# A change to a kernel

A Trainium2 kernel in Tile. Each change is traced through the code before it is run; then its result is given, and at the end why.

## The inputs

From the reference program:

~~~python
D_MODEL = 1024
BATCH = 1
SEQ = 1024
DEPTH = 1
MIX_WIDTH = D_MODEL
HG_WIDTH = MIX_WIDTH // 2
HG_HEAD_DIM = 128
HG_HEADS = HG_WIDTH // HG_HEAD_DIM
GL_WIDTH = MIX_WIDTH - HG_WIDTH
GL_HEADS = 4
GL_DV = GL_WIDTH // GL_HEADS
GL_DK = GL_DV // 2
GL_QK = GL_HEADS * GL_DK
GATE_RANK = 16
GATE_TAU = 16.0
CHUNK = 16
N_GROUPS = 8
EXPERTS_PER_GROUP = 8
N_EXPERTS = N_GROUPS * EXPERTS_PER_GROUP
TOP_K = 2
D_EXPERT = D_MODEL // 2
MOE_BLOCK = 128
DEEPNORM_ALPHA = (2.0 * DEPTH) ** 0.25
DEEPNORM_BETA = (8.0 * DEPTH) ** -0.25
LN_EPS = 1e-5
IN_SPLITS = (HG_WIDTH, HG_WIDTH, HG_WIDTH, HG_WIDTH, GL_QK, GL_QK, GL_WIDTH, GATE_RANK, GL_WIDTH)
IN_COLS = sum(IN_SPLITS)
kernel_name = 'hymba_hgrn2_gla_hmoe_deepnorm'
_drawn_inputs = setup_inputs
def setup_inputs(seed: int = 0) -> dict:
    key = jax.random.key(seed)
    ks = jax.random.split(key, 20)
    L = DEPTH
    f32 = jnp.float32
    def nrm(k, shape, scale):
        return jax.random.normal(k, shape, f32) * scale
    col_scale = jnp.concatenate([jnp.full((n,), DEEPNORM_BETA if i in (2, 6) else 1.0, f32)
                                 for i, n in enumerate(IN_SPLITS)])
    return {
        'x': nrm(ks[0], (BATCH, SEQ, D_MODEL), 1.0),
        'w_in': nrm(ks[1], (L, D_MODEL, IN_COLS), D_MODEL ** -0.5) * col_scale,
        'w_a2': nrm(ks[2], (L, GATE_RANK, GL_QK), GATE_RANK ** -0.5),
        'b_a': nrm(ks[3], (L, GL_QK), 0.1),
        'lb_logits': nrm(ks[4], (L + 1, HG_WIDTH), 0.5),
        'norm_h': 1.0 + nrm(ks[5], (L, HG_WIDTH), 0.02),
        'norm_g': 1.0 + nrm(ks[6], (L, GL_WIDTH), 0.02),
        'w_out': nrm(ks[7], (L, MIX_WIDTH, D_MODEL), MIX_WIDTH ** -0.5 * DEEPNORM_BETA),
        'ln1_g': 1.0 + nrm(ks[8], (L, D_MODEL), 0.02),
        'ln1_b': nrm(ks[9], (L, D_MODEL), 0.02),
        'w_group_router': nrm(ks[10], (L, D_MODEL, N_GROUPS), D_MODEL ** -0.5),
        'w_expert_router': nrm(ks[11], (L, D_MODEL, N_EXPERTS), D_MODEL ** -0.5),
        'w_gate': nrm(ks[12], (L, N_EXPERTS, D_MODEL, D_EXPERT), D_MODEL ** -0.5 * DEEPNORM_BETA),
        'w_up': nrm(ks[13], (L, N_EXPERTS, D_MODEL, D_EXPERT), D_MODEL ** -0.5 * DEEPNORM_BETA),
        'w_down': nrm(ks[14], (L, N_EXPERTS, D_EXPERT, D_MODEL), D_EXPERT ** -0.5 * DEEPNORM_BETA),
        'ln2_g': 1.0 + nrm(ks[15], (L, D_MODEL), 0.02),
        'ln2_b': nrm(ks[16], (L, D_MODEL), 0.02),
    }
def setup_inputs(seed=0):
    import zlib
    import numpy as np
    out = dict(_drawn_inputs(seed))
    spreads = {}
    factors = {'w_a2': 2.684,
     'b_a': 6.441,
     'norm_h': 8.0,
     'norm_g': 8.0,
     'ln1_g': 2.947,
     'ln1_b': 2.803,
     'ln2_g': 2.863,
     'ln2_b': 2.858}
    for name, (base, spread) in spreads.items():
        noise = np.random.default_rng([zlib.crc32(name.encode()), seed]).standard_normal(out[name].shape)
        drawn = base * np.exp(spread * noise) if base else spread * noise
        out[name] = __import__('jax').numpy.asarray(drawn.astype(out[name].dtype))
    for name, factor in factors.items():
        out[name] = (out[name] * factor).astype(out[name].dtype)
    return out
~~~

## The kernel

This version passes the check below. Parts that the changes do not touch are left out, as marked.

~~~python
from contextlib import ExitStack
import numpy as np
import concourse.bass as bass
import concourse.tile as tile
from concourse import mybir
from concourse._compat import with_exitstack
F32 = mybir.dt.float32
F32R = mybir.dt.float32r
BF = mybir.dt.bfloat16
I32 = mybir.dt.int32
AF = mybir.ActivationFunctionType
OP = mybir.AluOpType
AX = mybir.AxisListType
PSUM = bass.MemoryType.PSUM
T = 1024
D = 1024
NT = T // 128
KT = D // 128
NH = 8
NE = 64
FF = 512
CAP = 64
OVB = 128
NOV = 80
ALPHA = 2.0 ** 0.25
EPS = 1e-5
BIG = 4096.0
# ... lines 28 to 46 left out
def mixer_moe_kernel(ctx: ExitStack, tc: tile.TileContext, x_in, xT_in, wf_in, wv_in, wvg_in, wa2_in,
# ... lines 48 to 50 left out
    V, S, G, PE = nc.vector, nc.scalar, nc.gpsimd, nc.tensor
    cpool = ctx.enter_context(tc.tile_pool(name="consts", bufs=1))
    voap = ctx.enter_context(tc.tile_pool(name="voa", bufs=1))
    dram = ctx.enter_context(tc.tile_pool(name="dram", bufs=1, space=bass.MemoryType.DRAM))
    cst = cpool.tile([128, C_MSK], F32, name="cst")
    cols = cpool.tile([128, 66], F32, name="cols")
    ident = cst[:, C_ID:C_ID + 128]
    VOA = voap.tile([128, NT, NH, 128], F32, name="VOA")
    x1d = dram.tile([T, D], F32, name="x1d")
    yd = dram.tile([2 * T, D], F32, name="yd")
    lb = cpool.tile([128, 4], F32, name="lb")
    oml = cpool.tile([128, 4], F32, name="oml")
    def rstd_of(pool, var, n, nm):
        pad = dict(padded_shape=[128, 2 * NT])
        ve = pool.tile([128, n], F32, name=nm + "ve", **pad)
        V.tensor_scalar(ve, var, EPS, None, op0=OP.add)
        y = pool.tile([128, n], F32, name=nm + "y", **pad)
        t = pool.tile([128, n], F32, name=nm + "t", **pad)
        V.tensor_scalar(t.bitcast(I32), ve.bitcast(I32), 1, None, op0=OP.logical_shift_right)
# ... lines 70 to 75 left out
    def after(a, b, reason, kind=mybir.DependencyClass.Sync):
        tc.add_manual_dep(a.ins, b.ins.name, mybir.DependencyInfo(kind, mybir.DependencyReason.DATA), reason=reason)
    def order(a, b, reason):
        after(a, b, reason, mybir.DependencyClass.NoSync)
    xpool = tc.alloc_tile_pool(name="xT", bufs=1, side="right")
    xh = xpool.tile([128, KT, T], F32R, name="xh")
    xl = xpool.tile([128, KT, T], F32R, name="xl")
    psA = ExitStack()
    ps_tr = psA.enter_context(tc.tile_pool(name="ps_tr", bufs=3, space=PSUM))
    ps_ou = psA.enter_context(tc.tile_pool(name="ps_ou", bufs=3, space=PSUM))
    ps_proj = psA.enter_context(tc.tile_pool(name="ps_proj", bufs=2, space=PSUM))
    ps_sc = ps_tr
    gl = ExitStack()
    mc = gl.enter_context(tc.tile_pool(name="mixc", bufs=1))
    pers = gl.enter_context(tc.tile_pool(name="pers", bufs=1))
    g1 = gl.enter_context(tc.tile_pool(name="gla1", bufs=1))
    g2 = gl.enter_context(tc.tile_pool(name="gla2", bufs=2))
    small = gl.enter_context(tc.tile_pool(name="small", bufs=2))
    wst = tc.alloc_tile_pool(name="wst", bufs=2, side="right")
    wa2 = mc.tile([128, 256], F32, name="wa2")
    gaT = mc.tile([128, 256], F32, name="gaT")
    gahl = mc.tile([128, KT, 32], F32R, name="gahl")
    msk0 = mc.tile([128, 32], F32, name="msk0")
    mski = mc.tile([128, 160], I32, name="mski")
    zt = g2.tile([128, 512], F32, name="vt", bufs=2)[:, 0:256].bitcast(BF)
    V.memset(zt, 0.0)
    S.activation(zt[:, 0:1], zt[:, 0:1], AF.Sigmoid)
    zp = ps_tr.tile([128, 512], F32, name="trp")
    Kb = [pers.tile([128, T], F32, name=f"Kb{i}") for i in range(2)]
    Qb = [pers.tile([128, T], F32, name=f"Qb{i}") for i in range(2)]
    Ab = [pers.tile([128, NT, 128], F32, name=f"Ab{i}") for i in range(2)]
    Sg = [pers.tile([128, 256], F32, name=f"Sg{i}") for i in range(2)]
    ones = pers.tile([128, 128], F32, name="ones")
    queue, wts, late = [], {}, []
    done, count, cur, limit = [0], [0], [None], [0]
    def weights(i, parts=2):
# ... lines 112 to 114 left out
        hi = wst.tile([128, KT, 128], F32R, name="wh")
        lo = wst.tile([128, KT, 128], F32R, name="wl")
        m = KT // parts
        wts[i] = hi, lo
        for j in range(parts):
            ks = slice(j * m, j * m + m)
            raw = wst.tile([128, m, 128], F32, name="wr", bufs=1)
# ... lines 122 to 124 left out
    def block(i):
# ... lines 126 to 128 left out
        for n in range(2):
            ps = ps_proj.tile([128, 512], F32, name="pp")[:hi.shape[-1]]
# ... lines 131 to 139 left out
    def step():
# ... lines 141 to 153 left out
        return True
    def fill(n):
        end = count[0] + n
        while count[0] < end and step():
            pass
    def need(i):
        while done[0] <= i and step():
            pass
        while late:
            late.pop(0)[1]()
    def to_rows(h):
        def evac(ps, ts):
            vt = g2.tile([128, 512], F32, name="vt", bufs=2)
            S.copy(vt, ps)
            def turn():
                tp = ps_tr.tile([128, 4, 128], F32, name="trp")
                for i in range(4):
                    PE.transpose(tp[:, i], vt[:, i * 128:(i + 1) * 128], ident)
                V.tensor_copy(VOA[:, ts.start // 128:ts.stop // 128, h], tp)
            late.append((count[0] + 28, turn))
        return evac
    def gated(h):
        def evac(ps, ts):
            S.activation(ps, ps, AF.Silu)
            o = VOA[:, ts.start // 128:ts.stop // 128, h]
            V.tensor_tensor(o, o, ps.rearrange("p (a b) -> p a b", b=128), OP.mult)
        return evac
    def low_rank(ps, ts):
        for g in range(2):
            r = ts.start // 8 + 32 * g
            S.copy(gaT[r:r + 32], ps[:, g * 256:g * 256 + 256])
    kq = {}
    def k_tile(u):
        kq[u] = [g2.tile([128, T], F32, name=n) for n in ("k", "q")]
    def k_of(u):
        def evac(ps, ts):
            if ts.start == 0:
                k_tile(u)
            if u < 4:
                S.activation(kq[u][0][:, ts], ps, AF.Sigmoid)
            else:
                S.copy(kq[u][0][:, ts], ps)
        return evac
    def q_of(u):
        return lambda ps, ts: S.mul(kq[u][1][:, ts], ps, 128.0 ** -0.5 if u < 4 else 64.0 ** -0.5)
    at = {}
    def put(name, src, evac):
        at[name] = len(queue)
        queue.append((src, evac))
    def put_kq(u):
        f = 2 * u
        put(f"k{u}", wf_in[f], k_of(u))
        put(f"q{u}", wf_in[f + 1], q_of(u))
    def put_v(h):
        put(f"v{h}", (wv_in[h // 2] if h < 6 else wvg_in)[:, :, 128 * (h % 2):128 * (h % 2) + 128], to_rows(h))
    def put_gate(h):
        put(f"g{h}", wf_in[12 + h], gated(h))
# ... lines 211 to 225 left out
    def first_blocks():
        homes = ((g2, "osb"), (g2, "d"), (g2, "osb"), (g2, "d"), (g1, "KLt"), (g1, "QI"), (g2, "k"), (g2, "q"))
        xr = [pool.tile([128, KT, 128], F32, name=name) for pool, name in homes]
        raw = [g1.tile([128, KT, 128], F32, name=n) for n in ("lg", "P")]
        for i in range(2):
            wts[i] = [wst.tile([128, KT, 128], F32R, name=n) for n in ("wh", "wl")]
        def ks(i, parts=2):
            return slice(i * KT // parts, (i + 1) * KT // parts)
        def load_x(E, q, i, parts=2):
            E.dma_start(xr[q][:, ks(i, parts)], xT_in[q][:, ks(i, parts)])
        def load_w(E, w, i):
            E.dma_start(raw[w][:, ks(i)], queue[w][0][:, ks(i)])
        def split_w(w, i):
            hi, lo = wts[w]
            S.copy(hi[:, ks(i)], raw[w][:, ks(i)])
            V.tensor_tensor(lo[:, ks(i)], raw[w][:, ks(i)], hi[:, ks(i)], OP.subtract)
        def upper(q, i, parts, copy):
            return copy(xh[:, ks(i, parts), q * 128:q * 128 + 128], xr[q][:, ks(i, parts)])
        def lower(q, i, parts):
            ts = slice(q * 128, q * 128 + 128)
            return V.tensor_tensor(xl[:, ks(i, parts), ts], xr[q][:, ks(i, parts)], xh[:, ks(i, parts), ts], OP.subtract)
        Y = nc.sync
        load_w(S, 0, 0)
# ... lines 249 to 270 left out
        banks = [[ps_proj.tile([128, 512], F32, name="pp") for _ in range(2)] for _ in range(2)]
        def products(n, w, k, own, cs=slice(0, 512)):
            hi, lo = wts[w]
            ts = slice(n * 512 + cs.start, n * 512 + cs.stop)
            if own:
                PE.matmul(banks[n][w][:, cs], hi[:, k], xh[:, k, ts], start=(k == 0 and cs.start == 0), stop=False)
                PE.matmul(banks[n][w][:, cs], lo[:, k], xh[:, k, ts], start=False, stop=False)
            else:
                PE.matmul(banks[n][w], hi[:, k], xl[:, k, ts], start=False, stop=(k == KT - 1))
                if k == KT - 1:
                    queue[w][1](banks[n][w], ts)
        for h in range(2):
            for k in range(KT)[ks(0)]:
                products(0, 0, k, True, slice(256 * h, 256 * h + 256))
        for own in (True, False):
            for i in range(2):
                for w in range(own and i == 0, 2):
                    for k in range(KT)[ks(i)]:
                        products(0, w, k, own)
        for w in range(2):
            for own in (True, False):
                for k in range(KT):
                    products(1, w, k, own)
        done[0] = 2
        weights(2)
    def setup():
        ac = g1.tile([128, 512], F32, name="acc")
        mskf, gar = ac[:, 0:160], ac[:, 256:384].rearrange("p (k n) -> p k n", n=16)
        nc.sync.dma_start(mskf, const_in[:, C_MSK:])
        nc.sync.dma_start(gar, wvg_in[:, :, 256:272])
        nc.sync.dma_start(wa2, wa2_in)
        sm = small.tile([128, 4], F32, name="sm", bufs=1)
        e0 = small.tile([128, 4], F32, name="e0", bufs=1)
        e1 = small.tile([128, 4], F32, name="e1", bufs=1)
# ... lines 305 to 323 left out
    def prepare(u):
        k, q = kq[u]
        lg = g1.tile([128, T], F32, name="lg")
        P = g1.tile([128, T], F32, name="P")
        ready[u] = q, k, lg, P
        if u < 4:
            V.tensor_scalar(k, k, oml[:, u:u + 1], lb[:, u:u + 1], op0=OP.mult, op1=OP.add)
            S.activation(lg, k, AF.Ln)
            yield
            V.tensor_scalar(k, k, -1.0, 1.0, op0=OP.mult, op1=OP.add)
        else:
            p = u - 4
            ba = cols[:, 8 + p:9 + p]
            e = g2.tile([128, T], F32, name="d")
            for n in range(4):
                ts = slice(n * 256, (n + 1) * 256)
                zp_ = ps_proj.tile([128, 256], F32, name="pp")
                r = slice(32 * n, 32 * n + 32)
                PE.matmul(zp_, wa2[r, p * 128:(p + 1) * 128], gaT[r], start=True, stop=True)
                S.activation(e[:, ts], zp_, AF.Abs, bias=ba)
                V.tensor_scalar(lg[:, ts], zp_, ba, 0.0, op0=OP.add, op1=OP.min)
            yield
            S.activation(e, e, AF.Exp, scale=-1.0)
            S.activation(e, e, AF.Ln, bias=1.0)
            G.tensor_tensor(lg, lg, e, OP.subtract)
        yield
        for c in range(NT):
            cs = slice(c * 128, (c + 1) * 128)
            V.tensor_tensor_scan(P[:, cs], ones, lg[:, cs], 0.0, OP.mult, OP.add)
            if c % 2:
                yield
    def gla(u, n_0, n_lv, n_ch, before, during):
        h0, nh, sc = (u, 1, 1.0) if u < 4 else (2 * u - 4, 2, 1.0 / 16.0)
        q, k, lg, P = ready.pop(u)
        dk = 128 // nh
        W = nh * 128
        rows = [slice(hh * dk, (hh + 1) * dk) for hh in range(nh)]
        Pc = P.rearrange("p (c i) -> p c i", i=128)
        A = Ab
        KLt = g1.tile([128, NT, 128], F32, name="KLt")
        acc = g1.tile([128, nh, NT, 32], F32, name="acc", padded_shape=[128, 2, NT, 32])
# ... lines 365 to 367 left out
        def second(a, li):
            return a.rearrange("p c (n two h) -> p c n two h", two=2, h=1 << li)[:, :, :, 1] if li else a
        def masked(sps, li):
            for hh in range(nh):
                if li == 0:
                    V.tensor_tensor(acc[:, hh], sps[hh], msk0[:, None, :].to_broadcast([128, NT, 32]), OP.mult)
                else:
                    m = second(mski[:, None, 32 * li:32 * li + 32], li)
                    V.copy_predicated(second(acc[:, hh], li), m.to_broadcast([128, NT, 16 >> li, 1 << li]),
                                      sps[hh].rearrange("p c (n h) -> p c n h", h=1 << li))
        def banks(shape):
            n = shape[0] * shape[1]
            return [(ps_sc.tile([128, 512], F32, name="trp") if hh == 0 else ps_ou.tile([128, 512], F32, name="ou"))
                    [:, :n].rearrange("p (c t) -> p c t", c=shape[0]) for hh in range(nh)]
        made = {}
        def level(li):
# ... lines 384 to 388 left out
            if li == 0:
                lo_ = lg.rearrange("p (b two) -> p b two", two=2)[:, :, 1]
                e = g2.tile([128, T], F32, name="d")
# ... lines 392 to 398 left out
            else:
                nb = T // (2 * h)
                e = g2.tile([128, T], F32, name="d")
# ... lines 402 to 405 left out
                kp = V.tensor_tensor(Kv[:, :, 0], kv[:, :, 0], ev[:, :, 0], OP.mult)
                if li == 1 and carried:
                    order(kp, carried[-1], "the state of the unit in front goes first")
                G.tensor_tensor(ev[:, :, 1], Pv[:, :, 1], ref, OP.subtract)
# ... lines 410 to 412 left out
        def scores(li, Kt, Qt):
            if li < 5:
                sp = banks([NT, 16 if li else 32])
                for c in range(NT):
                    for hh in range(nh):
                        for j in range(4):
                            o = c * 128 + 32 * j
                            PE.matmul(sp[hh][32 * j:32 * j + 32, c], Kt[rows[hh], o:o + 32],
                                      second(Qt[rows[hh], None, o:o + 32], li)[:, 0], start=True, stop=True)
                masked(sp, li)
                if li == 4:
                    for hh in range(nh):
                        for j in range(4):
                            d_ = slice(32 * j, 32 * j + 32)
                            (G.tensor_copy if hh == 0 else S.copy)(A[hh][d_, :, d_], acc[d_, hh])
            elif li == 5:
                sp = banks([4, 32])
                for c in range(NT):
                    for hh in range(nh):
                        for b in range(2):
                            o = c * 128 + 64 * b
                            u_ = 64 * b + 32 * (c % 2)
                            PE.matmul(sp[hh][u_:u_ + 32, c // 2], Kt[rows[hh], o:o + 32],
                                      Qt[rows[hh], o + 32:o + 64], start=True, stop=True)
                for hh in range(nh):
                    for b in range(2):
# ... lines 439 to 441 left out
            elif nh == 1:
                sp = ps_sc.tile([128, 4, 64], F32, name="trp")
                for c in range(NT):
                    o = c * 128
                    u_ = 64 * (c % 2)
                    PE.matmul(sp[u_:u_ + 64, c // 2], Kt[:, o:o + 64], Qt[:, o + 64:o + 128], start=True, stop=True)
                for e in range(2):
                    S.copy(A[0][0:64, e::2, 64:128], sp[64 * e:64 * e + 64])
            else:
                sp = banks([NT, 64])
                for c in range(NT):
                    o = c * 128
                    for hh in range(nh):
                        PE.matmul(sp[hh][rows[hh], c], Kt[rows[hh], o:o + 64], Qt[rows[hh], o + 64:o + 128], start=True,
                                  stop=True)
                for hh in range(nh):
                    S.copy(A[hh][0:64, :, 64:128], sp[hh][rows[hh]])
        QI = g1.tile([128, T], F32, name="QI")
        gdec = small.tile([128, NT], F32, name="gdec")
        dd = {}
        def decayed_q():
            S.activation(QI, P, AF.Exp, scale=sc)
            order(V.tensor_copy(gdec, QI.rearrange("p (c i) -> p c i", i=128)[:, :, 127]), made[5], "scores go first")
            order(V.tensor_tensor(QI, q, QI, OP.mult), made[5], "scores go first")
        def decayed_k():
            d = dd[0] = g1.tile([128, T], F32, name="lg")
            G.tensor_tensor(d.rearrange("p (c i) -> p c i", i=128), Pc[:, :, 127:128].to_broadcast([128, NT, 128]),
                            Pc, OP.subtract)
            S.activation(d, d, AF.Exp, scale=sc)
            order(V.tensor_tensor(d, k, d, OP.mult), made[3], "scores go first")
        def turn_k(half):
            tp = ps_tr.tile([128, 4, 128], F32, name="trp")
            for i in range(4):
                c = half * 4 + i
                PE.transpose(tp[:, i], dd[0][:, c * 128:(c + 1) * 128], ident)
            S.copy(KLt[:, half * 4:half * 4 + 4], tp)
        kqs = {0: level(0)}
        fill(n_0)
        for li in range(7):
            if li < 6:
# ... lines 482 to 493 left out
        osb = [g2.tile([128, NT, 128], F32, name="osb") for _ in range(nh)]
        ssq2 = small.tile([128, 2, NT], F32, name="ssq")[:, :nh]
# ... lines 496 to 501 left out
        def state(c, up):
# ... lines 503 to 506 left out
            for hh in range(nh):
                r = slice(hh * dk, (hh + 1) * dk)
                w = slice(hh * 128, (hh + 1) * 128)
                if c == 0:
                    V.tensor_copy(Sn[r, w], up[r])
# ... lines 512 to 514 left out
        state(0, ps_ou.tile([128, 512], F32, name="ou")[:, 256:384])
        for c in range(NT):
            cs = slice(c * 128, (c + 1) * 128)
            ou = ps_ou.tile([128, 512], F32, name="ou")
            op = ou[:, :W]
            if c:
                PE.matmul(op, QI[:, cs], states[c - 1][:, :W], start=True, stop=False)
            for hh in range(nh):
                PE.matmul(op[:, hh * 128:(hh + 1) * 128], A[hh][:, c], VOA[:, c, h0 + hh], start=(c == 0),
# ... lines 524 to 526 left out
            for hh in range(nh):
                w = slice(hh * 128, (hh + 1) * 128)
                junk = small.tile([128, 128], BF, name="junk")
                S.activation(junk, op[:, w], AF.Square, accum_out=ssq[hh][:, c:c + 1])
                V.tensor_copy(osb[hh][:, c], op[:, w])
            next(steps, None)
            fill(n_ch)
        for _ in steps:
            pass
        def norm():
            sq = ssq2.rearrange("p h c -> p (h c)")
            V.tensor_scalar(sq, sq, 1.0 / 128, None, op0=OP.mult)
            rs = rstd_of(small, sq, nh * NT, "n").rearrange("p (h c) -> p h c", h=nh)
            for hh in range(nh):
                V.tensor_tensor(osb[hh], osb[hh], rs[:, hh, :, None].to_broadcast([128, NT, 128]), OP.mult)
        turns = [norm]
        for hh in range(nh):
            def turn(half, hh=hh):
                gain = cols[:, 10 + h0 + hh:11 + h0 + hh]
                tp = ps_tr.tile([128, 4, 128], F32, name="trp")
                for i in range(4):
                    PE.transpose(tp[:, i], osb[hh][:, half * 4 + i], ident)
                V.tensor_scalar(VOA[:, half * 4:half * 4 + 4, h0 + hh], tp, gain, None, op0=OP.mult)
            turns += [lambda half=half, turn=turn: turn(half) for half in range(2)]
        return turns
    def mixer():
        limit[0] = at["g6"]
        for i in range(12):
            PE.matmul(zp, zt[:, 0:128], zt, start=True, stop=True)
        first_blocks()
        setup()
# ... lines 558 to 568 left out
    tb = ctx.enter_context(tc.tile_pool(name="tables", bufs=1, reuse_waits="tile"))
    rank = tb.tile([128, NT, 2], F32, name="rank")
    gatev = tb.tile([128, NT, 2], F32, name="gatev")
    oh12 = tb.tile([128, 2, NT, NE], BF, name="oh12")
    oh1, oh2 = oh12[:, 0], oh12[:, 1]
    msum = tb.tile([128, NE], F32, name="msum")
    trib = tb.tile([128, 128], BF, name="trib")
    oneb = tb.tile([128, 128], BF, name="oneb")
# ... lines 577 to 581 left out
    gidx = tb.tile([128, NE // 2], I32, name="gidx")
    oidx = tb.tile([128, NE // 2], I32, name="oidx")
    tokf = tb.tile([128, NE // 2], F32, name="tokf")
    gcol = tb.tile([128, NE // 2], F32, name="gcol")
    b1 = ExitStack()
    woh, wol = {}, {}
    def load_wout(k, raws, bufs=None):
        for c in range(0, D, 512):
            cs = slice(c, c + 512)
            raw = raws.tile([128, 512], F32, name="raw", bufs=bufs)
            nc.sync.dma_start(raw, wout_in[k * 128:(k + 1) * 128, cs])
            S.copy(woh[k][:, cs], raw)
            V.tensor_tensor(wol[k][:, cs], raw, woh[k][:, cs], OP.subtract)
    W1N, W2N = 4, 4
    w2p = ctx.enter_context(tc.tile_pool(name="w2", bufs=W2N, reuse_waits="tile"))
    for k in range(0, KT, 2):
        wt = w2p.tile([128, 2, 2, D], F32R, name="w2u")
        for j in range(2):
            woh[k + j], wol[k + j] = wt[:, j, 0], wt[:, j, 1]
    ohp = b1.enter_context(tc.tile_pool(name="ohp", bufs=2, reuse_waits="tile"))
    def split(t, half):
        ot = VOA[:, t, 4 * half:4 * half + 4].rearrange("p h d -> p (h d)")
        oh = ohp.tile([128, 512], F32R, name="oh")
        ol = ohp.tile([128, 512], F32R, name="ol")
        S.copy(oh, ot)
        G.tensor_tensor(ol, ot, oh, OP.subtract)
        return oh, ol
    with tc.tile_pool(name="wor", bufs=4, reuse_waits="tile") as wor:
        for k in range(4):
            load_wout(k, wor)
        early = [split(t, 0) for t in range(2)]
    fill(1000)
    psA.close()
    wst.release()
    xpool.release()
    rp = b1.enter_context(tc.tile_pool(name="rp", bufs=2, reuse_waits="tile"))
    sp2 = b1.enter_context(tc.tile_pool(name="sp2", bufs=2, reuse_waits="tile"))
    wr = rp.tile([128, KT, 72], F32, name="wr", bufs=1)
    S.dma_start(wr, wr_in)
    w1p = ctx.enter_context(tc.tile_pool(name="w1", bufs=W1N, side="right", reuse_waits="tile"))
    preR = tc.alloc_tile_pool(name="preR", bufs=1, side="right", reuse_waits="tile")
    rows = preR.tile([128, 4, 2, 512], F32, name="w3u")
# ... lines 624 to 626 left out
    for e in range(0, NE, 2):
        units += [(w_, e + (b ^ (e // 2 % 2))) for w_ in (wg_in, wu_in, wd_in) for b in range(2)]
    NU = 6 * npair
    utile = {}
    def load_unit(i):
        if i >= NU:
            return None
        src, e = units[i]
        shape = [128, 4, D] if src is wd_in else [128, KT, FF]
        if i in (4, 5, 14):
            t = (preL if i == 5 else preR).tile(shape, F32, name="w3u")
        else:
            r = (i if i < 4 else i - 2 if i < 14 else i - 3) % (W1N + W2N)
            t = (w1p if r < W1N else w2p).tile(shape, F32, name="w1u" if r < W1N else "w2u")
        sv = src[e].rearrange("(p c) n -> p c n", c=4 if src is wd_in else KT)
        utile[i] = t
        if i < NU - NSPL:
            return nc.sync.dma_start(t, sv)
        if i % 2 == 0:
            pend.append((t, sv))
            return None
        for a_, b_ in ((0, 2), (2, 3), (3, 4)) if i == NU - 1 else ((0, 2), (2, 4)) if src is wd_in else ((0, 4), (4, KT)):
            for t_, s_ in (pend[-1], (t, sv)):
                d = nc.sync.dma_start(t_[:, a_:b_], s_[:, a_:b_])
        return d
    def load_after(i):
        if i not in (5, 14):
            load_unit(i + W1N + W2N + (2 if i < 5 else 1 if i < 14 else 0))
    pend = []
    NSPL = 12
    psB = ExitStack()
    ps_h = psB.enter_context(tc.tile_pool(name="ps_h", bufs=4, space=PSUM))
    ps_xt = psB.enter_context(tc.tile_pool(name="ps_xt", bufs=2, space=PSUM))
    ps_l = psB.enter_context(tc.tile_pool(name="ps_l", bufs=1, space=PSUM))
    ps_t = psB.enter_context(tc.tile_pool(name="ps_t", bufs=1, space=PSUM))
    tabp = ps_t.tile([128, NE], F32, name="tabp")
    def router(t):
        lt = lgt.pop(t)
        el = lt[:, 8:72].rearrange("p (g e) -> p g e", g=8)
        tl = lambda n, w, d=F32: sp2.tile([128, w], d, name=n)
# ... lines 667 to 671 left out
        sel = sp2.tile([128, 8, 8], F32, name="sel")
# ... lines 673 to 677 left out
        rtop[t] = V.tensor_tensor(oh12[:, :, t], expert[:, None, :].to_broadcast([128, 2, NE]),
                                  ei[:, 0:2, None].to_broadcast([128, 2, NE]), OP.is_equal)
        m = sp2.tile([128, NE], BF, name="m", bufs=3)
        msb = sp2.tile([128, NE], BF, name="msb", bufs=3)
# ... lines 682 to 686 left out
        enc = sp2.tile([128, 2], F32, name="enc", bufs=3)
# ... lines 688 to 710 left out
    def ranks(t, E=V):
        m, msb, enc = mt.pop(t)
        R = ps_l.tile([128, NE], F32, name="lp")
        PE.matmul(R, oneb, msb, start=True, stop=False)
        PE.matmul(R, trib, m, start=False, stop=True)
        rhs = sp2.tile([128, 2, 2, 2, 32], F32, name="rhs", bufs=1)
        ov = oh12[:, :, t].rearrange("p j (a b) -> p j b a", b=2)
        wide = lambda a: a[:, :, None, None].to_broadcast([128, 2, 2, 32])
        own = t == NT - 1
        if own:
            E.tensor_tensor(rhs[:, :, :, 0], ov, wide(enc), OP.mult)
        ops = []
        for j, oh in enumerate((oh1, oh2)):
            jk = sp2.tile([128, NE], BF, name="jk")
            ops.append(V.scalar_tensor_tensor(jk, oh[:, t], 1.0, R, op0=OP.mult, op1=OP.mult,
                                              accum_out=rank[:, t, j:j + 1]))
        if not own:
            E.tensor_tensor(rhs[:, :, :, 0], ov, wide(enc), OP.mult)
        so = sp2.tile([128, 2, CAP], F32, name="so", bufs=1)
        V.tensor_tensor(so, slots[:, None, :].to_broadcast([128, 2, CAP]),
                        rank[:, t, :, None].to_broadcast([128, 2, CAP]), OP.is_equal)
        if not own:
            E.tensor_tensor(rhs[:, :, :, 1], ov, wide(gatev[:, t]), OP.mult)
        rst[t] = so, rhs
        return ops
    def table_part(k, dst):
        so, rhs = rst[NT - 1]
        for j in range(2):
            for b in range(2):
                PE.matmul(dst[64 * b:64 * b + 64], so[:, j], rhs[:, j, b, k], start=(k == 1 and j == 0), stop=(j == 1))
    def tables(t):
        so, rhs = rst.pop(t)
        for j in range(2):
            for b in range(2):
                PE.matmul(tabp[64 * b:64 * b + 64], so[:, j], rhs[:, j, b].rearrange("p k a -> p (k a)"),
                          start=(t == 0 and j == 0), stop=False)
    hpt, mt, lgt, rtop, rst = {}, {}, {}, {}, {}
    def load_res(t):
        return nc.sync.dma_start(rt[t], x_in[t * 128:(t + 1) * 128].rearrange("p (a n) -> p a n", a=2))
    def w_out(t, half, ohl, behind=None):
        oh, ol = ohl
        hpt[t] = [ps_h.tile([128, 512], F32, name="hp") for _ in range(2)]
        for n, hp in enumerate(hpt[t]):
            ns = slice(n * 512, (n + 1) * 512)
            for i in range(4):
                k = 4 * half + i
                ks = slice(i * 128, i * 128 + 128)
                PE.matmul(hp, oh[:, ks], woh[k][:, ns], start=(i == 0), stop=False)
                PE.matmul(hp, oh[:, ks], wol[k][:, ns], start=False, stop=False)
                end = PE.matmul(hp, ol[:, ks], woh[k][:, ns], start=False, stop=(i == 3))
                if behind and i == 1 - n:
                    order(end, behind, "the router of the tile before goes first")
    def first_sum(t):
        r, hp = rt[t], hpt.pop(t)
        for n in range(2):
            V.scalar_tensor_tensor(r[:, n], r[:, n], ALPHA, hp[n], op0=OP.mult, op1=OP.add)
    def norm1(t):
        r, hp = rt[t], hpt.pop(t)
        st = sp2.tile([128, 2, 6], F32, name="st")
        for n in range(2):
            V.tensor_tensor(r[:, n], r[:, n], hp[n], OP.add)
            V.bn_stats(st[:, n], r[:, n])
        first = t % 2 == 0 and t < NT - 2
        if first:
            mvs[t + 1] = sp2.tile([128, 2, 2], F32, name="mv", bufs=2)
        mv2 = mvs[t + 1] if first else mvs.pop(t) if t < NT - 2 else sp2.tile([128, 1, 2], F32, name="mv1", bufs=2)
# ... lines 777 to 781 left out
        tl = lambda name: sp2.tile([128, n], F32, name=name + str(n))
        ve, hv, g, nrs, rs, nm = [tl(n_) for n_ in ("ve", "hv", "ge", "nrs", "rs", "nm")]
        V.tensor_scalar(ve, var, EPS, None, op0=OP.add)
        V.tensor_scalar(g.bitcast(I32), ve.bitcast(I32), 1, None, op0=OP.logical_shift_right)
# ... lines 786 to 798 left out
    def scaled_rows(t):
        r = rt[t]
        rs, nm, _ = stats[t]
        for n in range(2):
            S.activation(r[:, n], r[:, n], AF.Identity, bias=nm, scale=rs)
        S.dma_start(x1d[t * 128:(t + 1) * 128].rearrange("p (a n) -> p a n", a=2), r)
    def logits(t):
        r = rt[t]
        tps = []
        for half in range(2):
            tp = ps_xt.tile([128, 4, 128], F32, name="xtp")
# ... lines 810 to 812 left out
        lp = (ps_h.tile([128, 512], F32, name="hp") if t > NT - 3 else ps_l.tile([128, 72], F32, name="lp"))[:, :72]
        for half in range(2):
            xt = rp.tile([128, 4, 128], F32, name="xt", bufs=2)
# ... lines 816 to 820 left out
        lg = sp2.tile([128, 72], F32, name="lg", bufs=3)
# ... lines 822 to 826 left out
        V.scalar_tensor_tensor(lg, lp, rs, lg, op0=OP.mult, op1=OP.add)
        lgt[t] = lg
        return end
    csb = rp.tile([128, 2, 72], F32, name="csb", bufs=1)
    xa, xb = [rp.tile([128, 4, 128], F32, name="xt", bufs=2).rearrange("p a b -> p (a b)") for _ in range(2)]
# ... lines 832 to 843 left out
    slots = sp2.tile([128, CAP], F32, name="slots", bufs=1)
# ... lines 845 to 847 left out
    expert = sp2.tile([128, NE], F32, name="expert", bufs=1)
# ... lines 849 to 852 left out
    big2 = sp2.tile([128, 2], F32, name="big2", bufs=1)
# ... lines 854 to 859 left out
    for t in range(NT):
# ... lines 861 to 871 left out
        if t == 1:
            csp = ps_l.tile([128, 2, 72], F32, name="lp")
# ... lines 874 to 880 left out
        last = t == NT - 1
# ... lines 882 to 914 left out
    noff = tb.tile([128, NE // 2], F32, name="noff")
# ... lines 916 to 922 left out
    gt = ps_l.tile([128, 72], F32, name="lp")[:, 0:32]
    table_part(1, gt)
    V.scalar_tensor_tensor(noff, noff, 1.0, tokf, op0=OP.mult, op1=OP.add)
# ... lines 926 to 931 left out
    ps_g = mp.enter_context(tc.tile_pool(name="ps_g", bufs=2, space=PSUM))
    ps_y = mp.enter_context(tc.tile_pool(name="ps_y", bufs=2, space=PSUM))
    ps_x = mp.enter_context(tc.tile_pool(name="ps_x", bufs=2, space=PSUM))
    ps_c = mp.enter_context(tc.tile_pool(name="ps_c", bufs=2, space=PSUM))
    m1 = ctx.enter_context(tc.tile_pool(name="m1", bufs=1, reuse_waits="tile"))
    for xg in xgs[:2]:
        G.memset(xg, 0.0)
    mw = ctx.enter_context(tc.tile_pool(name="mw", bufs=2, reuse_waits="tile"))
    preL = tc.alloc_tile_pool(name="preL", bufs=1, reuse_waits="tile")
    yrings = []
    def yring(side):
        yrings.append(ctx.enter_context(tc.tile_pool(name="ys" + side, bufs=2, side=side, reuse_waits="tile")))
    load_unit(8)
    def gather(dst, idx):
        return G.indirect_dma_start(out=dst, out_offset=None, in_=x1d,
                             in_offset=bass.IndirectOffsetOnAxis(ap=idx, axis=0),
                             bounds_check=T - 1, oob_is_err=False)
    def scatter(dst, idx, src, rows):
        return G.indirect_dma_start(out=dst, out_offset=bass.IndirectOffsetOnAxis(ap=idx, axis=0),
                             in_=src, in_offset=None, bounds_check=rows - 1, oob_is_err=False)
    def transposed(src, halves=(0, 1)):
        xt = xts.rearrange("p (c s) -> p c s", c=KT)
        sv = src.rearrange("p (k c) -> p c k", c=KT)
        for half in halves:
            tp = ps_x.tile([128, 4, 128], F32, name="tp")
            for i in range(4):
                PE.transpose(tp[:, i], sv[:, half * 4 + i], ident)
            for i in range(4):
                c = half * 4 + i
                S.activation(xt[:, c], tp[:, i], AF.Identity, bias=cols[:, 42 + c:43 + c], scale=cols[:, 34 + c:35 + c])
        return xt
    def product(gp, up):
        sg = mw.tile([128, FF], F32, name="sg", bufs=1)
        S.activation(sg, gp, AF.Silu)
        V.tensor_tensor(sg, sg, up, OP.mult)
        return sg
    def hidden(sg):
        hp = ps_x.tile([128, 4, 128], F32, name="tp")
        sv = sg.rearrange("p (k c) -> p c k", c=4)
        for c in range(4):
            PE.transpose(hp[:, c], sv[:, c], ident)
        hT = mw.tile([128, 4, 128], F32, name="hT", bufs=1)
        V.tensor_copy(hT, hp)
        return hT
    def scaled(yps, n, gate_col, yh, yl):
        ns = slice(n * 512, (n + 1) * 512)
        S.mul(yh[:, ns], yps[n], gate_col)
        V.scalar_tensor_tensor(yl[:, ns], yps[n], gate_col, yh[:, ns], op0=OP.mult, op1=OP.subtract)
    def norm2(o, stats_of, w, root=None):
        mv = mw.tile([128, 2], F32, name="mv")
        V.bn_aggr(mv, stats_of.rearrange("p a b -> p (a b)"))
        ve, hv, g, rs = [mw.tile([128, 1], F32, name=n_) for n_ in ("zve", "zhv", "zg", "zy")]
        V.tensor_scalar(ve, mv[:, 1:2], EPS, None, op0=OP.add)
        V.tensor_scalar(hv, mv[:, 1:2], EPS, -0.5, op0=OP.add, op1=OP.mult)
        if root:
            S.activation(g, ve, AF.Sqrt)
            for n in range(2):
                ns = slice(n * 512, (n + 1) * 512)
                V.scalar_tensor_tensor(o[:, ns], root[n], mv[:, 0:1], w[0][:, ns], op0=OP.subtract, op1=OP.mult)
            V.reciprocal(rs, g)
# ... lines 992 to 999 left out
        return V.scalar_tensor_tensor(o, o, rs, w[1], op0=OP.mult, op1=OP.add)
    over = m1.tile([128, 1], I32, name="over")
    onum = m1.tile([128, 1], I32, name="onum")
    def count_check():
        msb = mw.tile([128, NE], BF, name="omsb", bufs=1)
        V.tensor_copy(msb, msum)
        cnt = ps_x.tile([128, NE], F32, name="tp")
        PE.matmul(cnt, oneb, msb, start=True, stop=True)
        f = mw.tile([128, NE], F32, name="omax", bufs=1)
        V.tensor_scalar(f, cnt, float(CAP), None, op0=OP.is_gt)
        V.tensor_reduce(over, f, AX.X, OP.max)
    one1 = m1.tile([128, 1], F32, name="one1")
    def gained(E, o):
        first = E.tensor_tensor(o, o, ln1[0], OP.mult)
        E.tensor_tensor(o, o, ln1[1], OP.add)
        return first
    GP = 4
    def group_rows(g):
        w = mw.tile([128, GP, 128], F32, name="sg", bufs=1)
        V.tensor_tensor(w, ident[:, None, :].to_broadcast([128, GP, 128]),
                        tokf[:, GP * g:GP * g + GP, None].to_broadcast([128, GP, 128]), OP.mult)
        tp = ps_x.tile([128, GP, 128], F32, name="tp")
        PE.matmul(tp.rearrange("p a b -> p (a b)"), one1.to_broadcast([128, 128]), w.rearrange("p a b -> p (a b)"),
                  start=True, stop=True)
        trow = mw.tile([128, GP, 128], F32, name="trow", bufs=1)
        S.copy(trow, tp)
        return trow
    def masks(trow, p, end=None):
        ms = []
        for q in range(p - p % GP, end or p + 1):
            m = mw.tile([128, 128], F32R, name="same", bufs=5)
            V.tensor_scalar(m, trow[:, p % GP], tokf[:, q:q + 1], None, op0=OP.is_equal)
            ms.append((q, m))
        return ms
    def add_rows(cps, ms, part=None):
        ops = [(n, q, m, j, i) for n in range(2) for j, (q, m) in enumerate(ms) for i in range(2)]
        for n, q, m, j, i in ops[part] if part else ops:
            PE.matmul(cps[n], m, ys[q][:, i, n * 512:(n + 1) * 512], start=(not part and j == 0 and i == 0),
                      stop=(not part and j == len(ms) - 1 and i == 1))
    def finish_rows(p, cps):
        xg = xgs[p % 3]
        st = mw.tile([128, 2, 6], F32, name="st")
        if p == npair - 1:
            for n in range(2):
                V.bn_stats(st[:, n], cps[n])
            norm2(xg, st, ln2, cps)
        else:
            for n in range(2):
                ns = slice(n * 512, (n + 1) * 512)
                V.scalar_tensor_tensor(xg[:, ns], xg[:, ns], ALPHA, cps[n], op0=OP.mult, op1=OP.add)
                V.bn_stats(st[:, n], xg[:, ns])
            norm2(xg, st, ln2)
        outs.append(scatter(out, oidx[:, p:p + 1], xg, T))
        return outs[-1]
# ... lines 1054 to 1059 left out
    def pairs():
        def spread(j, pool, name):
            tp = pool.tile([128, 4, 128], F32, name=name)
            for k in range(4):
                PE.matmul(tp[:, k], cols[:, 34 + 4 * j + k:35 + 4 * j + k].to_broadcast([128, 128]), ident, start=True,
                          stop=True)
            order(V.tensor_copy(lns[j // 2].rearrange("p (q c) -> p c q", c=8)[:, 4 * (j % 2):4 * (j % 2) + 4], tp), tabs,
                  "the tables go first")
        for j, (pool, name) in enumerate(((ps_g, "gu"), (ps_g, "gu"), (ps_y, "yp"), (ps_y, "yp"), (ps_c, "cp"),
                                          (ps_c, "cp"))):
            spread(j, pool, name)
        last = npair - 1
        xt, cps, ms, trow = transposed(xgs[0]), None, None, None
        for p in range(npair):
            if p < last:
                fetch = gather(xgs[(p + 1) % 3], gidx[:, p + 1:p + 2])
            gp = ps_g.tile([128, FF], F32, name="gu")
            up = ps_g.tile([128, FF], F32, name="gu")
            cps = [ps_c.tile([128, 512], F32, name="cp") for _ in range(2)] if p else None
            if p == last:
                g_ = gained(G, xgs[p % 3])
                add_rows(cps, ms)
                sent = finish_rows(p - 1, cps)
                order(sent, g_, "the residual of the last rows is ready early")
                own = w1p.tile([128, 2, D], F32, name="w1u")
                V.tensor_scalar(own[:, 1, 0:128], trow[:, p % GP], tokf[:, p:p + 1], None, op0=OP.is_equal)
                V.tensor_scalar(own[:, 1, 128:256], ident, ALPHA, None, op0=OP.mult)
                ms, cl = masks(trow, p, p), [ps_c.tile([128, 512], F32, name="cp") for _ in range(2)]
            for u, dst in ((0, gp), (2, up)):
                for c in range(KT):
                    if p == last and u == 2 and c == KT // 2:
                        for n in range(2):
                            PE.matmul(cl[n], own[:, 1, 128:256], xgs[p % 3][:, n * 512:(n + 1) * 512], start=True,
                                      stop=False)
                    for b in range(2):
                        PE.matmul(dst[64 * b:64 * b + 64], xt[:, c, 64 * b:64 * b + 64], utile[6 * p + u + b][:, c],
                                  start=(c == 0), stop=(c == KT - 1))
                for b in range(2):
                    load_after(6 * p + u + b)
                if u == 0:
                    sg = mw.tile([128, FF], F32, name="sg", bufs=1)
                    silu = S.activation(sg, gp, AF.Silu)
                    if p == last:
                        order(S.activation(mw.tile([128, 1], F32, name="zve"), one1, AF.Sqrt), silu, "one table, then the other")
                    if 0 < p < last:
                        add_rows(cps, ms)
                        sent = finish_rows(p - 1, cps)
                        if p == last - 1:
                            dr = G.drain()
                            order(dr, sent, "the rows that are complete go first")
                            order(dr, fetch, "all gathers are behind it")
            if p < last:
                g_ = gained(G, xgs[p % 3])
            if 0 < p < last:
                order(g_, sent, "the rows that are complete go first")
            V.tensor_tensor(sg, sg, up, OP.mult)
            if p == 0:
                spread(6, ps_c, "cp")
                spread(7, ps_c, "cp")
            if p < last:
                transposed(xgs[(p + 1) % 3], (0,))
            if p == last:
                add_rows(cl, ms, slice(0, 4))
            hT = hidden(sg)
            if p == last:
                add_rows(cl, ms, slice(4, 12))
            if p % GP and p < last:
                ms = masks(trow, p)
            yps = [ps_y.tile([128, 512], F32, name="yp") for _ in range(2)]
            if p == 2:
                preR.release()
                yring("right")
            if 0 < p < last:
                ys[p] = yrings[p // 2 % 2].tile([128, 2, D], F32R, name="y")
            def down(n, c):
                for b in range(2):
                    PE.matmul(yps[n][64 * b:64 * b + 64], hT[:, c, 64 * b:64 * b + 64],
                              utile[6 * p + 4 + b][:, c, n * 512:(n + 1) * 512], start=(c == 0), stop=(c == 3))
            if p < last - 1:
                for n in range(2):
                    for c in range(4):
                        down(n, c)
                    if n == 0:
                        xt = transposed(xgs[(p + 1) % 3], (1,))
                        if p % GP == 0:
                            trow = group_rows(p // GP)
                            ms = masks(trow, p)
                    if p:
                        scaled(yps, n, gcol[:, p:p + 1], ys[p][:, 0], ys[p][:, 1])
                if p == 0:
                    preL.release()
                    yring("left")
                    ys[p] = yrings[0].tile([128, 2, D], F32R, name="y")
                    for n in range(2):
                        scaled(yps, n, gcol[:, p:p + 1], ys[p][:, 0], ys[p][:, 1])
            else:
                if p < last:
                    xt = transposed(xgs[(p + 1) % 3], (1,))
                for c in range(4):
                    for n in range(2):
                        down(n, c)
                if p < last:
                    for n in range(2):
                        scaled(yps, n, gcol[:, p:p + 1], ys[p][:, 0], ys[p][:, 1])
            for b in range(2):
                load_after(6 * p + 4 + b)
            if p == npair // 2:
                count_check()
        y = own[:, 0]
        S.mul(y[:, 0:512], yps[0], gcol[:, last:last + 1])
        V.tensor_scalar(y[:, 512:D], yps[1], gcol[:, last:last + 1], None, op0=OP.mult)
        for n in range(2):
            PE.matmul(cl[n], own[:, 1, 0:128], y[:, n * 512:(n + 1) * 512], start=False, stop=True)
        finish_rows(last, cl)
    with tc.manual_schedule(engines={mybir.EngineType.PE}):
        pairs()
    def block_tables():
        bt = w1p.tile([128, 4096], F32, name="w1u")
        at = [0]
        def t1(w):
            at[0] += w
            return bt[:, at[0] - w:at[0]]
        mg = msum[0:1].rearrange("p (g e) -> p g e", g=8)
        V.tensor_tensor(mg, mg, first_slot(1), OP.subtract)
        msb = mw.tile([128, NE], BF, name="omsb", bufs=1)
        V.tensor_copy(msb, msum)
        cnt = ps_x.tile([128, NE], F32, name="tp")
        PE.matmul(cnt, oneb, msb, start=True, stop=True)
        nb, inc, st_ = t1(NE), t1(NE), t1(NE)
        V.tensor_scalar(nb, cnt, 0.0, None, op0=OP.is_gt)
        for k in range(1, 8):
            V.scalar_tensor_tensor(nb, cnt, float(OVB * k), nb, op0=OP.is_gt, op1=OP.add)
        one = t1(NE)
# ... lines 1193 to 1205 left out
        V.tensor_scalar(odd, oexp, 1, 1, op0=OP.logical_shift_right, op1=OP.bitwise_and)
# ... lines 1207 to 1209 left out
        for j, oh in enumerate((oh1, oh2)):
            pr = mw.tile([128, NT, NE], F32, name="sg", bufs=1)
# ... lines 1212 to 1216 left out
        V.tensor_scalar(fl, rk, float(OVB), None, op0=OP.is_ge)
# ... lines 1218 to 1220 left out
        for j, oh in enumerate((oh1, oh2)):
            pr = mw.tile([128, NT, NE], F32, name="sg", bufs=1)
# ... lines 1223 to 1225 left out
        op_ = ps_x.tile([128, 2, NOV], F32, name="tp")
        for q in range(NT * 2):
            t, j = divmod(q, 2)
            so = t1(OVB)
            V.tensor_scalar(so, cst[:, C_SL128:C_SL128 + OVB], sl[:, q:q + 1], None, op0=OP.is_equal)
            rhs = bt[:, 3456:3456 + 2 * NOV].rearrange("p (a b) -> p a b", a=2)
            en = t1(1)
# ... lines 1233 to 1244 left out
    def block(i):
        ei = nc.values_load(oexp[0:1, bass.ds(i, 1)], engines=(mybir.EngineType.SP,), min_val=0, max_val=NE - 1,
                            skip_runtime_bounds_check_because="counts of compares with 63 experts' ends")
        oi = mw.tile([128, 2], I32, name="oi", bufs=1)
        oc = mw.tile([128, 1], F32, name="oc", bufs=1)
# ... lines 1250 to 1255 left out
        gp = ps_g.tile([128, FF], F32, name="gu")
        up = ps_g.tile([128, FF], F32, name="gu")
        for src, dst in ((wg_in, gp), (wu_in, up)):
            wt = w2p.tile([128, KT, FF], F32, name="w2u")
# ... lines 1260 to 1263 left out
        wt = w2p.tile([128, 4, D], F32, name="w2u")
        nc.sync.dma_start(wt, wd_in[bass.ds(ei, 1)].rearrange("e (p c) n -> p (e c) n", c=4))
        yo = xgs[1]
        for n in range(2):
            ns = slice(n * 512, (n + 1) * 512)
            yp = ps_y.tile([128, 512], F32, name="yp")
# ... lines 1270 to 1273 left out
    def block_sums():
        for t in range(NT):
# ... lines 1276 to 1283 left out
            st = mw.tile([128, 2, 6], F32, name="st")
# ... lines 1285 to 1291 left out
    with tc.For_i(0, nfl):
        ovt = w1p.tile([128, 4, NOV], F32, name="w1u")
# ... lines 1294 to 1301 left out
_INS = ("x", "xT", "wf", "wv", "wvg", "wa2", "cols", "wout", "ln", "wr", "wg", "wu", "wd", "const")
# ... lines 1303 to 1334 left out
def kernel(**inputs):
# ... lines 1336 to 1340 left out
    for name in _INS:
        a = lay[name]
        arrays[f"in_{name}_dram"] = a
        args.append(nc.dram_tensor(f"in_{name}_dram", a.shape, mybir.dt.from_np(a.dtype), kind="ExternalInput").ap())
    args.append(nc.dram_tensor("out_0_dram", (T, D), F32, kind="ExternalOutput").ap())
# ... lines 1346 to 1350 left out
~~~

## The check

Each version is built for the chip and then run in the instruction-level simulator with its race detector on. The run must end, and the outputs must be finite and agree with the reference within bounds. A version can fail by a data race, a semaphore race, a deadlock, NaN or inf, wrong values, a read of memory that it has not written, or a refusal by the build. The simulator fills memory that was never written with NaN and refuses most reads of bytes that still belong to an earlier tile. Tile gives a tile its slot at its first write; tiles of one tag take their slots in the order in which the code first writes them, while other ready work may be reordered; a deadlock over slots is found when the kernel is built.

## Change 1, to the kernel above

~~~diff
--- before.py
+++ after.py
@@ -337,12 +337,13 @@
             e = g2.tile([128, T], F32, name="d")
             for n in range(4):
                 ts = slice(n * 256, (n + 1) * 256)
-                zp_ = ps_proj.tile([128, 256], F32, name="pp")
+                zp_ = ps_tr.tile([128, 256], F32, name="trp")
                 r = slice(32 * n, 32 * n + 32)
                 PE.matmul(zp_, wa2[r, p * 128:(p + 1) * 128], gaT[r], start=True, stop=True)
                 S.activation(e[:, ts], zp_, AF.Abs, bias=ba)
                 V.tensor_scalar(lg[:, ts], zp_, ba, 0.0, op0=OP.add, op1=OP.min)
-            yield
+                if n % 2:
+                    yield
             S.activation(e, e, AF.Exp, scale=-1.0)
             S.activation(e, e, AF.Ln, bias=1.0)
             G.tensor_tensor(lg, lg, e, OP.subtract)
@@ -645,7 +646,8 @@
         if i % 2 == 0:
             pend.append((t, sv))
             return None
-        for a_, b_ in ((0, 2), (2, 3), (3, 4)) if i == NU - 1 else ((0, 2), (2, 4)) if src is wd_in else ((0, 4), (4, KT)):
+        cuts = (0, 2, 3, 4) if i == NU - 1 else (0, 4, 6, KT) if i == NU - 3 else (0, 2, 4) if src is wd_in else (0, 4, KT)
+        for a_, b_ in zip(cuts, cuts[1:]):
             for t_, s_ in (pend[-1], (t, sv)):
                 d = nc.sync.dma_start(t_[:, a_:b_], s_[:, a_:b_])
         return d
@@ -1078,16 +1080,16 @@
             cps = [ps_c.tile([128, 512], F32, name="cp") for _ in range(2)] if p else None
             if p == last:
                 g_ = gained(G, xgs[p % 3])
+                own = w1p.tile([128, 2, D], F32, name="w1u")
+                V.tensor_scalar(own[:, 1, 0:128], trow[:, p % GP], tokf[:, p:p + 1], None, op0=OP.is_equal)
+                V.tensor_scalar(own[:, 1, 128:256], ident, ALPHA, None, op0=OP.mult)
                 add_rows(cps, ms)
                 sent = finish_rows(p - 1, cps)
                 order(sent, g_, "the residual of the last rows is ready early")
-                own = w1p.tile([128, 2, D], F32, name="w1u")
-                V.tensor_scalar(own[:, 1, 0:128], trow[:, p % GP], tokf[:, p:p + 1], None, op0=OP.is_equal)
-                V.tensor_scalar(own[:, 1, 128:256], ident, ALPHA, None, op0=OP.mult)
                 ms, cl = masks(trow, p, p), [ps_c.tile([128, 512], F32, name="cp") for _ in range(2)]
             for u, dst in ((0, gp), (2, up)):
                 for c in range(KT):
-                    if p == last and u == 2 and c == KT // 2:
+                    if p == last and u == 2 and c == 0:
                         for n in range(2):
                             PE.matmul(cl[n], own[:, 1, 128:256], xgs[p % 3][:, n * 512:(n + 1) * 512], start=True,
                                       stop=False)
~~~

### Trace

1. The hunks.
- Hunk 1: `zp_` in `prepare` moves from `ps_proj` tag "pp" (2 slots) to `ps_tr` tag "trp" (3 slots), shape [128, 256] fp32. The `yield` after the loop becomes one after n=1 and one after n=3.
- Hunk 2: `load_unit` takes its DMA slices from `cuts`; unit NU-3 gets three slices.
- Hunk 3: the "w1u" tile `own` and its two VectorE writes move above `add_rows` and `finish_rows(p - 1, cps)`. The matmuls that open `cl[0]`, `cl[1]` (tag "cp", 2 slots) move from c=4 to c=0.

2. Hunk 1, size. `zp_` takes 1 KiB per partition; the tag already holds [128, 512] fp32 tiles of one 2 KiB bank. PSUM stays at 3+3+2 = 8 banks. Each `zp_` is first written by its matmul with `start=True` and read over the same 256 columns.

3. Do the row tiles collide? `r` is 0:32, 32:64, 64:96, 96:128, four row tiles. The Trainium skill, PSUM — Partial Sum Buffer, says different row tiles must not access one bank together. Each trip allocates its own tile, so n=0,1,2 can hold three banks, and n=3 reuses a bank only after that tile's Abs and `tensor_scalar` release it. The ScalarE and VectorE reads of one `zp_` are two engines on one tile, which Tile serialises. Against earlier "trp" score tiles, the handover also waits on their readers, `masked` or `S.copy`.

4. Can the three "trp" slots lock? `banks` takes "trp" for hh=0 and releases it in the same `scores` call; `turn_k`, `turn` and the `to_rows` closure write and read `tp` within one call. `zp` has only the 12 opening matmuls. Each `zp_` is read before the next is allocated, and both yields fall after the readers. Those readers also need slots for `e` ("d") and `lg`, first written at n=0 as before; the old holders of those tags are read by `level` and `decayed_k`/`turn_k`. A `turn_k` written before `prepare` gets its "trp" first write earlier in tag order, so it does not queue behind `zp_`. Where `prepare` is advanced relative to `turn_k` is left out (mixer, gla lines 482 to 501).

5. The extra yield. For u≥4 the yields go from 1+1+4 = 6 to 7. The chunk loop calls `next(steps, None)` 8 times and `for _ in steps: pass` drains the rest, so all of `prepare` is emitted. Between n=1 and n=2 the chunk code runs on "ou", `osb`, `junk` and `fill`; the printed part writes neither `e` nor `lg`. Exp on `e` still follows n=3, when columns 0:1024 are written.

6. Hunk 2. With 32 pairs NU=192, and splitting covers i=180..191. NU-3=189, 189 mod 6 = 3, a `wu_in` unit of shape [128, 8, 512], paired with 188 from `pend[-1]`, also `wu_in`. Slices (0,4), (4,6), (6,8) cover 0..7 once. For 191 (0,2,3,4) reproduces the old three slices; 185 gives (0,2),(2,4); 181, 183, 187 give (0,4),(4,8). Matmul c reads `[:, c]`, inside one slice. No byte is missed or written twice.

7. Hunk 3, slots of "w1u". For i≥14, r=(i-3) mod 8: 186→7, 187→0, 188→1, 189→2, 190→3, 191→4. So 187 to 190 fill all four w1p slots; 186 and 191 are in w2p. `load_after(i)` loads i+8: 187 to 189 are written during pair 29 (after units 179) and pair 30 (180, 181), and 190 with 191 after unit 183. All precede `own` in code order, both before and after the change.

8. So `own` gets a slot only when 187 is released, after the u=0 gate matmuls of pair 31. Its writes now stand before `finish_rows(30)` in the code. Is there a cycle? TensorE order is fixed by `manual_schedule`: `add_rows(cps, ms)`, gate matmuls, `cl` matmuls. `add_rows` needs `ms` and `ys[28..30]`, written in pair 30. Gate matmuls need `xt`, units 186, 187 and `gp`, none depending on `own`. They finish, 187 is released, `own` is written. Even with VectorE holding code order, `finish_rows(30)` then runs and frees both "cp" slots.

9. The `cl` matmuls at c=0 need `own[:, 1, 128:256]`, the gained `xgs[1]` (31 mod 3) from GpSimd, and the two "cp" slots. `finish_rows(30)` reads `cps`, `xgs[0]` and `ln2`, and waits on nothing behind the `cl` matmuls. The `order(sent, g_)` edge links two GpSimd instructions and is untouched. `masks(trow, 31, 31)` takes three of five "same" slots; the fourth old mask frees after `add_rows`.

10. Accumulation. `cl[n]` are separate banks from `up`. `start=True` is still the first write of each; `add_rows(cl, ...)` with `part` and the final `stop=True` matmul follow. `trow[:, 3]` comes from `group_rows(7)` at p=28, and `tokf` and `ident` are written earlier, so the moved reads see identical values.

11. Weighing. No certain fault appears; a "trp" slot cycle through the unprinted step order remains possible. The riskiest access is the earlier write of `own` into a full four-slot tag, closed by the gate matmuls on `utile[6 * p + u + b]` preceding the `u == 2 and c == 0` matmuls. The version is expected to pass.

Verdict before the run: it passes the check (chance of passing: 80 in 100).

### Result

The version passed the check.

## Why change 1 passed

A near version failed with a data race:

~~~text
PsumBankConflict: PSUM bank conflict (core 0): PE WRITE(trp_2857) and the earlier PE WRITE(trp_2857) both use PSUM bank 1, partitions 0-31, and nothing orders them: the earlier instruction is PE instruction #1782 and engine PE is only synchronized with PE instructions through #1766. PSUM collision: two Tensor Engine matmuls from different row tiles (stationary operands at SBUF partitions 0 and 32, tiling mode 32x128) write the same PSUM bank quadrant (partitions 0-127 and 0-127) without ordering. The PE array runs different row tiles of one tiling mode concurrently; on trn2 this is NRT error 1004 (PSUM_COLLISION) at 4 or more fp32 columns per matmul and silently wrong sums at 1-2 columns.
[cut]
~~~

From that version to this one:

~~~diff
--- before.py
+++ after.py
@@ -336,15 +336,13 @@
             ba = cols[:, 8 + p:9 + p]
             e = g2.tile([128, T], F32, name="d")
-            for h in range(2):
-                ts = slice(h * 512, (h + 1) * 512)
-                zp_ = ps_tr.tile([128, 512], F32, name="trp")
-                for n in (2 * h, 2 * h + 1):
-                    r = slice(32 * n, 32 * n + 32)
-                    PE.matmul(zp_[:, n % 2 * 256:n % 2 * 256 + 256], wa2[r, p * 128:(p + 1) * 128], gaT[r], start=True,
-                              stop=True)
-                    fill(4 - 4 * (n % 2))
+            for n in range(4):
+                ts = slice(n * 256, (n + 1) * 256)
+                zp_ = ps_tr.tile([128, 256], F32, name="trp")
+                r = slice(32 * n, 32 * n + 32)
+                PE.matmul(zp_, wa2[r, p * 128:(p + 1) * 128], gaT[r], start=True, stop=True)
                 S.activation(e[:, ts], zp_, AF.Abs, bias=ba)
                 V.tensor_scalar(lg[:, ts], zp_, ba, 0.0, op0=OP.add, op1=OP.min)
-                yield
+                if n % 2:
+                    yield
             S.activation(e, e, AF.Exp, scale=-1.0)
             S.activation(e, e, AF.Ln, bias=1.0)
~~~

The most fragile place is the four matmuls in `prepare` whose operands `wa2[r, ...]` and `gaT[r]` start at partitions 0, 32, 64 and 96. These are four row tiles. The Trainium skill, "PSUM — Partial Sum Buffer", states that different row tiles must not access one bank at the same time, even in different columns, and that software must separate them. The message states the same rule.

The line that keeps it right is `zp_ = ps_tr.tile([128, 256], F32, name="trp")` inside `for n in range(4)`. Each matmul gets its own tile, padded to a bank. A bank is reused only after the Abs and the `tensor_scalar` on the earlier tile have released it. The original had the same protection under tag "pp".

The near version put n = 2h and 2h+1 into the two halves of one [128, 512] tile. The run reported two PE writes of `trp_2857` in bank 1, #1782 unordered, with stationary operands at partitions 0 and 32. On tag "trp" in the printed code, only the pair n=0, n=1 has these offsets. For the detector, `fill(4)` between them did not order them: the message has PE synchronized only through #1766. The skill page reports error 1004 from 4 fp32 columns upward, and these matmuls write 256. Neither version was run on the chip.

The trace in hindsight. The forecast was right. Step 3 decided it: one tile per row tile, and reuse only after the readers finish. Step 7 is false in "187 to 189 are written during pair 29 (after units 179) and pair 30 (180, 181)". Odd 187 is issued after unit 179, but even 188 goes to `pend` and is written with 189 after unit 181. The conclusion stands. Step 8 is false in placing all of `ys[28..30]` in pair 30: `ys[28]` and `ys[29]` are written in pairs 28 and 29. Step 9 miscounts in "the fourth old mask": pair 30 leaves three masks, q = 28 to 30, so two of the five slots are free and the third new mask waits for `add_rows` to release an old one. Neither changes the outcome. Steps 4 and 5 rested on left-out lines: the caller of `prepare` and the definition of `steps`. Steps 6 and 7 took 32 pairs as given; the line that sets `npair` is left out, though the printed loop `for e in range(0, NE, 2)` fits it. The pass settles the "trp" and "w1u" slot-cycle doubts, since the build finds such deadlocks.

To carry over. When matmuls of one tiling mode with operands at different 32-partition row offsets are moved or merged in PSUM, check that no two row tiles write the same bank and quadrant unless a wait or an explicit drain orders them, for example by giving each row tile its own PSUM tile; disjoint columns of one bank and program order on TensorE do not separate them.
